# A change to a kernel

A Trainium2 kernel in Tile. Each change is traced through the code before it is run; then its result is given, and at the end why.

## The inputs

From the reference program:

~~~python
D_MODEL = 1024
BATCH = 1
SEQ = 1024
DEPTH = 2
CHUNK = 64
PAST_CHUNKS = 8
BAND = (PAST_CHUNKS + 1) * CHUNK
PAD = PAST_CHUNKS * CHUNK
N_LAYERS_A = DEPTH // 2
N_LAYERS_B = DEPTH - N_LAYERS_A
HEAD_DIM = 64
A_HEADS = D_MODEL // HEAD_DIM
A_WIDTH = A_HEADS * HEAD_DIM
MAX_REL = 128
B_HEADS = D_MODEL // (2 * HEAD_DIM)
B_WIDTH = B_HEADS * 2 * HEAD_DIM
ROT_DIM = HEAD_DIM // 4
ROPE_THETA = 500000.0
Q_BLOCK = 128
RMS_EPS = 1e-6
NEG_INF = -1e30
kernel_name = "yoco_chunked_relpos_diff_attention_trunk"
_drawn_inputs = setup_inputs
def setup_inputs(seed: int = 0) -> dict:
    key = jax.random.key(seed)
    ks = jax.random.split(key, 20)
    f32 = jnp.float32
    nrm = lambda k, shp, s: jax.random.normal(k, shp, f32) * s
    x = jax.random.normal(ks[0], (BATCH, SEQ, D_MODEL), f32)
    offset = jax.random.randint(ks[1], (BATCH, 1), 0, 64, dtype=jnp.int32) * CHUNK
    positions = (offset + jnp.arange(SEQ, dtype=jnp.int32)[None, :]).astype(jnp.int32)
    return {
        "x": x,
        "positions": positions,
        "a_norm_pre": 1.0 + nrm(ks[2], (N_LAYERS_A, D_MODEL), 0.01),
        "a_w_in": nrm(ks[3], (N_LAYERS_A, D_MODEL, 4 * A_WIDTH), D_MODEL ** -0.5),
        "a_rel_bias": nrm(ks[4], (N_LAYERS_A, A_HEADS, 2 * MAX_REL + 1), 0.5),
        "a_w_out": nrm(ks[5], (N_LAYERS_A, A_WIDTH, D_MODEL), A_WIDTH ** -0.5),
        "a_norm_post": 1.0 + nrm(ks[6], (N_LAYERS_A, D_MODEL), 0.01),
        "kv_norm": 1.0 + nrm(ks[7], (D_MODEL,), 0.01),
        "kv_w": nrm(ks[8], (D_MODEL, 2 * B_WIDTH), D_MODEL ** -0.5),
        "b_norm_pre": 1.0 + nrm(ks[9], (N_LAYERS_B, D_MODEL), 0.01),
        "b_w_in": nrm(ks[10], (N_LAYERS_B, D_MODEL, 2 * B_WIDTH), D_MODEL ** -0.5),
        "b_lambda_q1": nrm(ks[11], (N_LAYERS_B, HEAD_DIM), 0.1),
        "b_lambda_k1": nrm(ks[12], (N_LAYERS_B, HEAD_DIM), 0.1),
        "b_lambda_q2": nrm(ks[13], (N_LAYERS_B, HEAD_DIM), 0.1),
        "b_lambda_k2": nrm(ks[14], (N_LAYERS_B, HEAD_DIM), 0.1),
        "b_subln": 1.0 + nrm(ks[15], (N_LAYERS_B, 2 * HEAD_DIM), 0.01),
        "b_w_out": nrm(ks[16], (N_LAYERS_B, B_WIDTH, D_MODEL), B_WIDTH ** -0.5),
        "b_norm_post": 1.0 + nrm(ks[17], (N_LAYERS_B, D_MODEL), 0.01),
    }
def setup_inputs(seed=0):
    import zlib
    import numpy as np
    out = dict(_drawn_inputs(seed))
    spreads = {}
    factors = {'a_norm_pre': 3.009,
     'a_norm_post': 5.557,
     'kv_norm': 7.52,
     'b_norm_pre': 7.511,
     'b_subln': 8.0,
     'b_norm_post': 8.0}
    for name, (base, spread) in spreads.items():
        noise = np.random.default_rng([zlib.crc32(name.encode()), seed]).standard_normal(out[name].shape)
        drawn = base * np.exp(spread * noise) if base else spread * noise
        out[name] = __import__('jax').numpy.asarray(drawn.astype(out[name].dtype))
    for name, factor in factors.items():
        out[name] = (out[name] * factor).astype(out[name].dtype)
    return out
~~~

## The kernel

This version passes the check below.

~~~python
import heapq
import math
from collections import defaultdict
from contextlib import ExitStack
import concourse.bass as bass
import concourse.tile as tile
from concourse import mybir
from concourse.masks import make_identity
from concourse._compat import with_exitstack
F32 = mybir.dt.float32
F32R = mybir.dt.float32r
BF16 = mybir.dt.bfloat16
I32 = mybir.dt.int32
AF = mybir.ActivationFunctionType
ALU = mybir.AluOpType
AX = mybir.AxisListType
PSUM = bass.MemoryType.PSUM
DRAM = bass.MemoryType.DRAM
S = 1024
D = 1024
P = 128
NT = S // P
NC = D // P
AH = 16
NREL = 257
EPS = 1e-6
NEG = -1.0e30
BIG = 3.0e38
LAM_INIT = 0.8 - 0.6 * math.exp(-0.3 * 1)
INV2PI = 1.0 / (2.0 * math.pi)
RMAGIC = 12582912.0
def _split_two_pi(bits, n):
    out, rem = [], 2.0 * math.pi
    for k in range(n):
        e = math.floor(math.log2(abs(rem)))
        q = 2.0 ** (e - bits + 1)
        c = math.floor(rem / q) * q
        out.append(c)
        rem -= c
    out.append(rem)
    return out
TWO_PI_PARTS = _split_two_pi(11, 3)
def bcast_rows(ap, n):
    return ap.broadcast_to([P, n])
class Ticks:
    def __init__(self):
        self.pos = self.seq = 0
        self.pre = defaultdict(list)
        self.post = defaultdict(list)
        self.filler = None
    def at(self, t, fn):
        self.pre[max(t, self.pos)].append(fn)
    def after(self, t, fn):
        self._put(max(t, self.pos), fn, 1)
    def later(self, k, fn, rank=1):
        self._put(self.pos + k, fn, rank)
    def _put(self, t, fn, rank):
        self.seq += 1
        heapq.heappush(self.post[t], (rank, self.seq, fn))
    def tick(self, n):
        todo = self.pre[self.pos]
        while todo:
            todo.pop(0)()
        more = False
        if self.filler is not None:
            for _ in range(n):
                if next(self.filler, self) is self:
                    self.filler = None
                    break
            more = self.filler is not None
        todo = self.post[self.pos]
        while todo:
            heapq.heappop(todo)[2]()
        self.pos += 1
        return more
    def run(self, n, per):
        for _ in range(n):
            self.tick(per)
    def drain(self, per):
        while self.tick(per):
            pass
@with_exitstack
def trunk(ctx, tc, x, positions, a_norm_pre, a_w_in, a_rel_rev, a_w_out, a_norm_post,
          kv_norm, kv_w, b_norm_pre, b_w_in, lq1, lk1, lq2, lk2, b_subln, b_w_out,
          b_norm_post, rope_freq, rope_sign, out):
    nc = tc.nc
    V, A, G, T = nc.vector, nc.scalar, nc.gpsimd, nc.tensor
    dma = nc.sync.dma_start
    adma = nc.scalar.dma_start
    K = Ticks()
    x2 = x[0]
    o2 = out[0]
    w_in_a = a_w_in[0].rearrange("(c p) n -> p c n", p=P)
    w_out_a = a_w_out[0].rearrange("(c p) n -> p c n", p=P)
    w_kv = kv_w.rearrange("(c p) n -> p c n", p=P)
    w_in_b = b_w_in[0].rearrange("(c p) n -> p c n", p=P)
    w_out_b = b_w_out[0].rearrange("(c p) n -> p c n", p=P)
    rel = a_rel_rev[0]
    cp = ctx.enter_context(tc.tile_pool(name="const", bufs=1))
    mp = ctx.enter_context(tc.tile_pool(name="main", bufs=2))
    dp = ctx.enter_context(tc.tile_pool(name="scratch", bufs=1, space=DRAM))
    psS = ctx.enter_context(tc.tile_pool(name="psS", bufs=1, space=PSUM))
    psP = ctx.enter_context(tc.tile_pool(name="psP", bufs=3, space=PSUM))
    psT = ctx.enter_context(tc.tile_pool(name="psT", bufs=2, space=PSUM))
    psV = ctx.enter_context(tc.tile_pool(name="psV", bufs=1, space=PSUM))
    bias_t = [dp.tile([NT + 1, P, 640], F32, name=f"bias_t{h}") for h in range(AH)]
    rev = dp.tile([AH, 383], F32, name="rev")
    skew = [dp.tile([P * 383], F32, name=f"skew{h}") for h in range(AH)]
    otA = [dp.tile([D, 256], F32, name=f"otA{p}") for p in range(4)]
    otB = [dp.tile([D, 256], F32, name=f"otB{p}") for p in range(4)]
    hsc = [dp.tile([P, D], F32, name=f"hsc{t}") for t in range(NT)]
    trig = dp.tile([2, P, S], F32, name="trig")
    R1 = cp.tile([P, 16, 1024], F32R, name="R1")
    R2 = cp.tile([P, 16, 1024], F32R, name="R2")
    ident = cp.tile([P, P], F32, name="ident")
    mhalf = cp.tile([P, 1], F32, name="mhalf")
    mone = cp.tile([P, 1], F32, name="mone")
    halfpi = cp.tile([P, 1], F32, name="halfpi")
    def st():
        return mp.tile([P, 1], F32, tag="st", name="st", bufs=20)
    def acc_tile():
        return psP.tile([P, 512], F32, tag="pp", name="acc")
    def tp_tile():
        return psT.tile([P, 512], F32, tag="tp", name="tp")
    def av_tile():
        return psV.tile([P, 512], F32, tag="av", name="av")
    def inverse(a):
        r = st()
        G.tensor_tensor(out=r, in0=a, in1=mone, op=ALU.pow)
        return r
    def rstd_of(sums, n):
        r = st()
        if len(sums) == 2:
            G.tensor_scalar(out=r, in0=sums[0], scalar1=sums[1], scalar2=1.0 / n, op0=ALU.add, op1=ALU.mult)
            G.tensor_scalar(out=r, in0=r, scalar1=1.0, scalar2=EPS, op0=ALU.mult, op1=ALU.add)
        else:
            G.tensor_scalar(out=r, in0=sums[0], scalar1=1.0 / n, scalar2=EPS, op0=ALU.mult, op1=ALU.add)
        G.tensor_tensor(out=r, in0=r, in1=mhalf, op=ALU.pow)
        return r
    def sumsq(src, dump):
        ss = st()
        A.activation(dump, src, AF.Square, accum_out=ss)
        return ss
    def hi_of(src, hi):
        A.copy(out=hi, in_=src)
    def lo_of(src, hi, lo):
        V.tensor_tensor(out=lo, in0=src, in1=hi.bitcast(F32), op=ALU.subtract)
    def w_dma(view, cols):
        w = mp.tile([P, NC, P], F32, tag="wst", name="wst", bufs=2)
        ins = adma(out=w, in_=view[:, :, cols:cols + P])
        return w, ins
    def w_split(w, gain):
        hi = mp.tile([P, NC, P], F32R, tag="whi", name="whi", bufs=2)
        lo = mp.tile([P, NC, P], F32R, tag="wlo", name="wlo", bufs=2)
        if gain is None:
            G.tensor_scalar(out=hi, in0=w, scalar1=1.0, scalar2=1.0, op0=ALU.mult, op1=ALU.mult)
            K.later(1, lambda: lo_of(w, hi, lo), 2)
        else:
            G.tensor_tensor(out=w, in0=w, in1=gain.unsqueeze(2).broadcast_to([P, NC, P]), op=ALU.mult)
            K.later(2, lambda: hi_of(w, hi))
            K.later(3, lambda: lo_of(w, hi, lo), 2)
        return hi, lo
    class Weights:
        def __init__(self, specs):
            self.specs, self.raw, self.cut, self.loads = specs, {}, {}, []
        def load(self, k):
            if k < len(self.specs):
                self.raw[k], ins = w_dma(*self.specs[k][:2])
                self.loads.append(ins)
        def split(self, k):
            self.load(k + 1)
            self.cut[k] = w_split(self.raw[k], self.specs[k][2])
    def mm_group(w, xT):
        hi, lo = w
        acc = acc_tile()
        for c in range(NC):
            T.matmul(acc, lhsT=hi[:, c, :], rhs=xT(0, c), start=(c == 0), stop=False)
            yield acc
            T.matmul(acc, lhsT=hi[:, c, :], rhs=xT(1, c), start=False, stop=False)
            yield acc
            T.matmul(acc, lhsT=lo[:, c, :], rhs=xT(0, c), start=False, stop=(c == NC - 1))
            yield acc
    ORDER = ((0, 0), (1, 0), (0, 1), (1, 1), (2, 0), (3, 0), (2, 1), (3, 1))
    def proj_stream(W, xT, done):
        seq = [(u, kind, half) for u in range(8) for kind, half in ORDER]
        for n, (u, kind, half) in enumerate(seq):
            m = 0
            for acc in mm_group(W.cut[4 * u + kind], xT(half)):
                m += 1
                if m == 2 and n + 1 < len(seq):
                    k = 4 * seq[n + 1][0] + seq[n + 1][1]
                    if k not in W.cut:
                        W.split(k)
                if m == 24:
                    done(u, kind, half, acc)
                yield
    pcol = cp.tile([P, 8], I32, name="pcol")
    p0 = cp.tile([P, 1], I32, name="p0")
    dma(out=pcol, in_=positions.rearrange("o (p j) -> p (o j)", j=8))
    adma(out=p0, in_=positions[:, 0:1].broadcast_to([P, 1]))
    xts = {}
    def x_load(t):
        if t < 3:
            xts[t] = mp.tile([P, D], F32, tag="h", name="xt", bufs=3)
        elif t == 3:
            xts[t] = mp.tile([P, NC, P], F32, tag="wlo", name="xt", bufs=2).rearrange("p c n -> p (c n)")
        elif t < 7:
            xts[t] = lp.tile([P, D], F32, tag="s", name="xt", bufs=4)
        else:
            xts[t] = lp.tile([P, D], F32, tag="bb", name="xt", bufs=3)
        dma(out=xts[t], in_=x2[t * P:(t + 1) * P, :])
    x_load(0)
    gbc = mp.tile([P, D], F32, tag="gbc", name="gbc", bufs=1)
    dma(out=gbc, in_=a_norm_pre.broadcast_to([P, D]))
    for t in range(1, 4):
        x_load(t)
    WA = Weights([(w_in_a, kc * D + u * P, None) for u in range(8) for kc in (1, 0, 2, 3)])
    make_identity(nc, ident)
    ctx.enter_context(tc.manual_schedule())
    G.memset(mhalf, -0.5)
    G.memset(mone, -1.0)
    G.memset(halfpi, 0.5 * math.pi)
    xr = {}
    def x_rstd(t):
        return rstd_of([sumsq(xts[t], R2[:, 10 + t % 2, :])], D)
    frame = cp.tile([P, 8], I32, name="frame")
    G.iota(frame, pattern=[[1, 8]], base=0, channel_multiplier=8)
    ph = cp.tile([P, 8], I32, name="ph")
    pl = cp.tile([P, 8], I32, name="pl")
    p0h = cp.tile([P, 2], I32, name="p0h")
    dh = cp.tile([P, 8], F32, name="dh")
    dl = cp.tile([P, 8], F32, name="dl")
    p0f = cp.tile([P, 2], F32, name="p0f")
    fr = cp.tile([P, 8], F32, name="fr")
    dev = cp.tile([P, 1], F32, name="dev")
    V.tensor_scalar(out=ph, in0=pcol, scalar1=16, scalar2=None, op0=ALU.arith_shift_right)
    V.tensor_scalar(out=pl, in0=pcol, scalar1=65535, scalar2=None, op0=ALU.bitwise_and)
    V.tensor_scalar(out=p0h[:, 0:1], in0=p0, scalar1=16, scalar2=None, op0=ALU.arith_shift_right)
    V.tensor_scalar(out=p0h[:, 1:2], in0=p0, scalar1=65535, scalar2=None, op0=ALU.bitwise_and)
    V.tensor_copy(out=p0f, in_=p0h)
    V.tensor_copy(out=fr, in_=frame)
    V.tensor_copy(out=dh, in_=ph)
    V.tensor_copy(out=dl, in_=pl)
    V.tensor_scalar(out=dh, in0=dh, scalar1=p0f[:, 0:1], scalar2=65536.0, op0=ALU.subtract, op1=ALU.mult)
    V.scalar_tensor_tensor(out=dl, in0=dl, scalar=p0f[:, 1:2], in1=fr, op0=ALU.subtract, op1=ALU.subtract)
    V.tensor_tensor(out=dl, in0=dl, in1=dh, op=ALU.add)
    V.tensor_tensor(out=dl, in0=dl, in1=dl, op=ALU.mult)
    V.tensor_reduce(out=dev, in_=dl, axis=AX.X, op=ALU.max)
    fps = tp_tile()
    T.transpose(fps[0:1, 0:P], dev, ident)
    flf = cp.tile([1, 1], F32, name="flf")
    fli = cp.tile([1, 1], I32, name="fli")
    V.tensor_reduce(out=flf, in_=fps[0:1, 0:P], axis=AX.X, op=ALU.max)
    V.tensor_scalar(out=flf, in0=flf, scalar1=1.0, scalar2=None, op0=ALU.min)
    V.tensor_copy(out=fli, in_=flf)
    for t in range(2):
        xr[t] = x_rstd(t)
        if t == 0:
            WA.load(0)
    flag = nc.values_load(fli[0:1, 0:1], min_val=0, max_val=1)
    with tc.tile_pool(name="general", bufs=1) as gp, tc.If(flag > 0):
        general_bias(nc, tc, gp, positions, rel, bias_t)
    lp = ctx.enter_context(tc.tile_pool(name="late", bufs=2))
    lsum = cp.tile([P, 2], F32, name="lsum")
    nlam = cp.tile([P, 1], F32, name="nlam")
    sub = cp.tile([P, 1], F32, name="sub")
    kvg = cp.tile([P, NC], F32, name="kvg")
    bng = cp.tile([P, NC], F32, name="bng")
    fq = cp.tile([P, 1], F32, name="fq")
    sg = cp.tile([P, 1], F32, name="sg")
    cells = {}
    def small_loads():
        lt = lp.tile([P, 512], F32, tag="g", name="lt", bufs=4)
        cells["lv"] = lv = lt[:, 0:256].rearrange("p (k n) -> p k n", n=64)
        cells["lprod"] = lt[:, 256:384].rearrange("p (k n) -> p k n", n=64)
        for k, a in enumerate((lq1, lk1, lq2, lk2)):
            dma(out=lv[:, k, :], in_=a.broadcast_to([P, 64]))
        dma(out=sub, in_=b_subln.rearrange("o p -> p o"))
        dma(out=kvg, in_=kv_norm.rearrange("(c p) -> p c", p=P))
        dma(out=bng, in_=b_norm_pre[0].rearrange("(c p) -> p c", p=P))
        dma(out=fq, in_=rope_freq)
        dma(out=sg, in_=rope_sign)
    def small_work():
        lv, lprod = cells["lv"], cells["lprod"]
        V.tensor_tensor(out=lprod, in0=lv[:, 0::2, :], in1=lv[:, 1::2, :], op=ALU.mult)
        V.tensor_reduce(out=lsum, in_=lprod, axis=AX.X, op=ALU.add)
        A.activation(lsum, lsum, AF.Exp)
        V.tensor_scalar(out=nlam, in0=lsum[:, 1:2], scalar1=lsum[:, 0:1], scalar2=-LAM_INIT,
                        op0=ALU.subtract, op1=ALU.add)
        V.tensor_scalar(out=sub, in0=sub, scalar1=0.5 * (1.0 - LAM_INIT), scalar2=None, op0=ALU.mult)
    def bias_table():
        rr_t = lp.tile([P, S], F32, tag="bb", name="rr_t", bufs=3)
        tabr, rr = rr_t[0:AH, 0:NREL], rr_t[0:AH, 512:512 + 383]
        dma(out=tabr, in_=rel)
        def fill():
            V.tensor_scalar(out=rr[:, 0:127], in0=tabr[:, 0:1].broadcast_to([AH, 127]), scalar1=8.0, scalar2=None,
                            op0=ALU.mult)
            V.tensor_scalar(out=rr[:, 127:383], in0=tabr[:, 0:256], scalar1=8.0, scalar2=None, op0=ALU.mult)
            dma(out=rev, in_=rr)
        K.later(6, fill)
    def bias_skew(h):
        dma(out=skew[h].rearrange("(o p x) -> o p x", o=1, x=383),
            in_=rev[h:h + 1].unsqueeze(1).broadcast_to([1, P, 383]))
    def bias_build(h, k):
        def part1():
            b = mp.tile([P, D], F32, tag="h", name="b", bufs=3)
            dma(out=b[:, 384:640], in_=skew[h][127:127 + P * 382].rearrange("(p x) -> p x", x=382)[:, 0:256])
            K.later(4, lambda: part2(b))
        def part2(b):
            V.tensor_copy(out=b[:, 0:384], in_=b[:, 384:385].broadcast_to([P, 384]))
            V.memset(b[64:128, 0:64], NEG)
            V.memset(b[0:64, 576:640], NEG)
            dma(out=bias_t[h][NT], in_=b[:, 0:640])
        K.later(k, lambda: bias_skew(h))
        K.later(k + 4, part1)
    def uT_dst(R, t):
        half, k = t // 4, (t % 4) * P
        return lambda hl, cg: R[:, half * 8 + cg * 4:half * 8 + cg * 4 + 4, hl * 512 + k:hl * 512 + k + P]
    def uT(R):
        return lambda half: lambda hl, c: R[:, half * 8 + c, hl * 512:(hl + 1) * 512]
    def transposed(u, cg, dst):
        pt = tp_tile()
        for k in range(4):
            c = cg * 4 + k
            T.transpose(pt[:, k * P:(k + 1) * P], u[:, c * P:(c + 1) * P], ident)
        pv = pt.rearrange("p (c n) -> p c n", n=P)
        K.later(0, lambda: hi_of(pv, dst(0, cg)))
        K.later(1, lambda: lo_of(pv, dst(0, cg), dst(1, cg)))
    def norm_in(t, k):
        def b():
            xt = xts[t]
            r = x_rstd(t) if t not in xr else xr[t]
            K.later(1, lambda: V.scalar_tensor_tensor(out=xt, in0=xt, scalar=r, in1=gbc,
                                                      op0=ALU.mult, op1=ALU.mult), 0)
            for cg in range(2):
                K.at(K.pos + 2 + cg, lambda cg=cg: transposed(xt, cg, uT_dst(R1, t)))
        K.after(k, b)
    def slots_of(R):
        def qq(half, head):
            return R[:, half * 8 + head, :].rearrange("p (l n) -> p l n", l=2)
        def ks(par, half):
            return R[:, par * 8 + 2 + half, :].rearrange("p (h n) -> p h n", h=2)
        def vv(par, half):
            return R[:, par * 8 + 4 + half, :].rearrange("p (b n) -> p b n", b=4)
        def pt(k):
            return R[:, 14 + k % 2, :].rearrange("p (l n) -> p l n", l=2)
        return qq, ks, vv, pt
    qqA, ksA, vvA, ptA = slots_of(R2)
    qqB, ksB, vvB, ptB = slots_of(R1)
    ptc = [0]
    def halves(m):
        return slice(64 * m, 64 * m + 64), slice(64 - 64 * m, 128 - 64 * m)
    def split_q(src, qq, half, k):
        def lo():
            for m in range(2):
                r, o = halves(m)
                q = qq(half, m)
                lo_of(src[r, :], q[r, 0, :], q[r, 1, :])
                dma(out=q[o].bitcast(F32), in_=q[r].bitcast(F32))
        def hi():
            for m in range(2):
                r, o = halves(m)
                hi_of(src[r, :], qq(half, m)[r, 0, :])
        K.later(k, hi)
        K.later(k + 1, lo)
    def split_k(src, kt, k):
        def hi():
            for m in range(2):
                r, o = halves(m)
                hi_of(src[r, :], kt[r, m, :])
        def lo():
            for m in range(2):
                r, o = halves(m)
                lo_of(src[r, :], kt[r, m, :], kt[o, m, :])
        K.later(k, hi)
        K.later(k + 1, lo)
    def v_tokens(acc, view, hi, lo):
        vt = lp.tile([P, 512], F32, tag="px", name="vt", bufs=3)
        K.later(0, lambda: A.copy(out=vt, in_=acc))
        def tr():
            pt = tp_tile()
            for b in range(4):
                T.transpose(pt[:, b * P:(b + 1) * P], vt[:, b * P:(b + 1) * P], ident)
            pv = view(pt)
            K.later(0, lambda: hi_of(pv, hi))
            K.later(1, lambda: lo_of(pv, hi, lo))
        K.at(K.pos + 2, tr)
    def gate(acc, gl):
        th = lp.tile([P, 512], F32, tag="px", name="th", bufs=3)
        g = lp.tile([P, 512], F32, tag="g", name="g", bufs=4)
        gl.append(g)
        K.later(0, lambda: A.activation(th, acc, AF.Tanh, scale=0.5))
        K.later(1, lambda: V.scalar_tensor_tensor(out=g, in0=th, scalar=1.0, in1=acc, op0=ALU.add, op1=ALU.mult))
    def store(dst, u, ot):
        dma(out=dst[u * P:(u + 1) * P, :], in_=ot)
        stored[dst.name] += 1
    gA = defaultdict(list)
    gB = defaultdict(list)
    def doneA(u, kind, half, acc):
        par = u % 2
        if kind == 0:
            split_k(acc, ksA(par, half), 0)
        elif kind == 2:
            v = vvA(par, half).rearrange("p b (h l n) -> p b h l n", h=2, l=2)
            v_tokens(acc, lambda pt: pt.rearrange("p (b h n) -> p b h n", b=4, h=2),
                     v[:, :, :, 0, :], v[:, :, :, 1, :])
        elif kind == 1:
            split_q(acc, qqA, half, 0)
        else:
            gate(acc, gA[u])
    def qk(qq, ksf, head, i, j0):
        sp = psS.tile([P, 1024], F32, tag="sp", name="sp")
        q = qq(i // 4, head)
        lo_c, hi_c = j0 * P, (i + 1) * P
        for kh in range(2):
            a, b = max(lo_c, kh * 512), min(hi_c, kh * 512 + 512)
            if a >= b:
                continue
            for l in range(2):
                T.matmul(sp[:, a:b], lhsT=q[:, l, (i % 4) * P:(i % 4 + 1) * P],
                         rhs=ksf(kh)[:, head, a - kh * 512:b - kh * 512],
                         start=(l == 0), stop=(l == 1))
        return sp[:, lo_c:hi_c]
    def scores(sp, add, w):
        s = lp.tile([P, 1024], F32, tag="s", name="s", bufs=4)
        mx = st()
        V.tensor_tensor_reduce(out=s[:, 0:w], in0=sp, in1=add, op0=ALU.add,
                               op1=ALU.min, scale=-0.125, scalar=BIG, accum_out=mx)
        return s, mx
    def expo(s, mx, w):
        sums = st()
        A.activation(s[:, 0:w], s[:, 0:w], AF.Exp, bias=mx, scale=-1.0, accum_out=sums)
        return sums
    def attA(u, base):
        par = u % 2
        for sidx in range(8):
            pr, hh = sidx // 2, sidx % 2
            attA_pair(u, par, pr, hh, base + 6 * sidx)
    avs = {}
    def attA_pair(u, par, pr, hh, t0):
        i0, i1 = 2 * pr, 2 * pr + 1
        sm = {}
        def head(i, t):
            j0 = max(0, i - 4)
            w = (i + 1 - j0) * P
            cell = {}
            def load():
                bt = lp.tile([P, 1024], F32, tag="bb", name="bt", bufs=3)
                dma(out=bt[:, 640 - w:640],
                    in_=bias_t[2 * u + hh][bass.ds(flag * (i - NT) + NT, 1)]
                    .rearrange("o p c -> (o p) c")[:, 640 - w:640])
                cell["b"] = bt
            def mm():
                cell["sp"] = qk(qqA, lambda kh: ksA(par, kh), hh, i, j0)
            def red():
                cell["s"], cell["mx"] = scores(cell["sp"], cell["b"][:, 640 - w:640], w)
                sm[i] = (cell["s"], j0)
            def ex():
                sums = expo(cell["s"], cell["mx"], w)
                r = inverse(sums)
                s = cell["s"]
                G.tensor_scalar(out=s[:, 0:w], in0=s[:, 0:w], scalar1=r, scalar2=0.5,
                                op0=ALU.mult, op1=ALU.mult)
            K.after(t - 6, load)
            K.at(t, mm)
            K.after(t, red)
            K.after(t + 1, ex)
        head(i0, t0)
        head(i1, t0 + 3)
        a0, a1 = max(0, i0 - 4), max(0, i1 - 4)
        units = [(j, (i0, i1)) for j in range(a1, i0 + 1)]
        if a0 < a1:
            units.append((a0, (i0,)))
        units.append((i1, (i1,)))
        groups, cur = [], []
        for un in units:
            if sum(len(z[1]) for z in cur) + len(un[1]) > 4:
                groups.append(cur)
                cur = []
            cur.append(un)
        groups.append(cur)
        def batch(b, grp, t):
            def tr():
                tp = tp_tile()
                col = 0
                for j, iis in grp:
                    for i in iis:
                        s, j0 = sm[i]
                        T.transpose(tp[:, col:col + P], s[:, (j - j0) * P:(j - j0 + 1) * P], ident)
                        col += P
                pt = ptA(ptc[0])
                ptc[0] += 1
                K.later(0, lambda: hi_of(tp[:, 0:col], pt[:, 0, 0:col]))
                K.later(1, lambda: lo_of(tp[:, 0:col], pt[:, 0, 0:col], pt[:, 1, 0:col]), 0)
                K.at(K.pos + 3, lambda: av(pt))
            def av(pt):
                if b == 0 and hh == 0:
                    avs[0] = av_tile()
                acc = avs[0]
                col = 0
                for n_, (j, iis) in enumerate(grp):
                    n = P * len(iis)
                    o0 = hh * 256 + (0 if iis[0] == i0 else P)
                    first = b == 0 and n_ == 0
                    last = b == len(groups) - 1 and n_ == len(grp) - 1
                    for l in range(2):
                        T.matmul(acc[:, o0:o0 + n], lhsT=vvA(par, j // 4)[:, j % 4, hh * P:(hh + 1) * P],
                                 rhs=pt[:, l, col:col + n], start=(first and l == 0),
                                 stop=(last and l == 1))
                    col += n
                if last and hh == 1:
                    combine(acc)
            K.at(t, tr)
        def combine(acc):
            tt = lp.tile([P, 256], F32, tag="o", name="tt", bufs=4)
            ot = lp.tile([P, 256], F32, tag="o", name="ot", bufs=4)
            g = gA[u][pr // 2][:, (pr % 2) * 256:(pr % 2 + 1) * 256]
            def c1():
                A.copy(out=tt[0:64, :], in_=acc[64:128, 0:256])
                A.copy(out=tt[64:128, :], in_=acc[0:64, 256:512])
            def c2():
                V.tensor_tensor(out=ot[0:64, :], in0=acc[0:64, 0:256], in1=tt[0:64, :], op=ALU.add)
                V.tensor_tensor(out=ot[64:128, :], in0=acc[64:128, 256:512], in1=tt[64:128, :], op=ALU.add)
            def c3():
                G.tensor_tensor(out=ot, in0=ot, in1=g, op=ALU.mult)
                K.later(1, lambda: store(otA[pr], u, ot))
            K.later(0, c1)
            K.later(1, c2)
            K.later(2, c3)
        for b, grp in enumerate(groups):
            batch(b, grp, t0 + (7, 8, 10)[b])
    def wout(view, R, n, k):
        def chunks(c):
            cs = slice(n * 512, (n + 1) * 512)
            w = mp.tile([P, 2, 512], F32, tag="h", name="w", bufs=3)
            adma(out=w, in_=view[:, c:c + 2, cs])
            hi = R[:, n * 8 + c:n * 8 + c + 2, 0:512]
            lo = R[:, n * 8 + c:n * 8 + c + 2, 512:1024]
            K.later(4, lambda: G.tensor_scalar(out=hi, in0=w, scalar1=1.0, scalar2=1.0,
                                               op0=ALU.mult, op1=ALU.mult))
            K.later(5, lambda: lo_of(w, hi, lo), 2)
        for c in range(0, NC, 2):
            K.after(k + c, lambda c=c: chunks(c))
    stored = defaultdict(int)
    class OutTiles:
        def __init__(self, src):
            self.src, self.raw, self.cut = src, {}, {}
        def load(self, t):
            if t < NT:
                src = self.src[t // 2]
                assert stored[src.name] == 8
                o = mp.tile([P, NC, P], F32, tag="wst", name="oT", bufs=2)
                dma(out=o, in_=src.rearrange("(c p) n -> p c n", p=P)[:, :, (t % 2) * P:(t % 2 + 1) * P])
                self.raw[t] = o
        def split(self, t):
            o = self.raw[t]
            hi = mp.tile([P, NC, P], F32R, tag="whi", name="ohi", bufs=2)
            lo = mp.tile([P, NC, P], F32R, tag="wlo", name="olo", bufs=2)
            G.tensor_scalar(out=hi, in0=o, scalar1=1.0, scalar2=1.0, op0=ALU.mult, op1=ALU.mult)
            K.later(1, lambda: lo_of(o, hi, lo), 0)
            self.cut[t] = (hi, lo)
    OUT = [(0, 0), (1, 0), (0, 1), (1, 1)] + [(t, n) for t in range(2, NT) for n in range(2)]
    def out_stream(O, R, gpost, res, dst, more):
        ys, fin = {}, {}
        for gi, (t, n) in enumerate(OUT):
            hi, lo = O.cut[t]
            y = acc_tile()
            ys[t, n] = y
            m = 0
            for c in range(NC):
                for lhs, l in ((hi, 0), (hi, 1), (lo, 0)):
                    T.matmul(y, lhsT=lhs[:, c, :], rhs=R[:, n * 8 + c, l * 512:(l + 1) * 512],
                             start=(m == 0), stop=(m == 23))
                    m += 1
                    if m == 2:
                        if gi + 1 < len(OUT) and OUT[gi + 1][0] not in O.cut:
                            O.split(OUT[gi + 1][0])
                        if n == 1:
                            h = mp.tile([P, D], F32, tag="h", name="hres", bufs=3)
                            dma(out=h, in_=res(t))
                            fin[t] = h
                    if m == 4 and gi + 2 < len(OUT) and OUT[gi + 2][0] not in O.raw:
                        O.load(OUT[gi + 2][0])
                    if m == 24:
                        if n == 0:
                            ys[t, 0] = early(t, y)
                        else:
                            finish(t, ys[t, 0], y, fin[t], gpost, dst(t), more)
                    yield
    def early(t, y):
        dump = lp.tile([P, 512], F32, tag="px", name="ye", bufs=3)
        ss = sumsq(y, dump)
        if t >= 2:
            return y, ss
        A.copy(out=dump, in_=y)
        return dump, ss
    def finish(t, first, y1, h, gpost, dst, more):
        y0, s0 = first
        z = mp.tile([P, D], F32, tag="h", name="z", bufs=3)
        r = rstd_of([s0, sumsq(y1, z[:, 512:1024])], D)
        def b():
            for k, y in enumerate((y0, y1)):
                cs = slice(k * 512, (k + 1) * 512)
                V.scalar_tensor_tensor(out=z[:, cs], in0=y, scalar=r, in1=gpost[0][:, cs],
                                       op0=ALU.mult, op1=ALU.mult)
        def c():
            V.tensor_tensor(out=h, in0=h, in1=z, op=ALU.add)
            dma(out=dst, in_=h)
            if more is not None:
                more(t, h, z)
        K.later(1, b, 0)
        K.later(2, c, 0)
    def trig_tables(half, step):
        cs = slice(half * 512, (half + 1) * 512)
        ang, n, na = (lp.tile([P, 512], F32, tag=tag, name=tag, bufs=1) for tag in ("sw0", "sw1", "mask"))
        dma(out=ang.bitcast(I32), in_=positions[:, cs].broadcast_to([P, 512]))
        def ts(o, i, s1, s2, op0, op1=None):
            return lambda: V.tensor_scalar(out=o, in0=i, scalar1=s1, scalar2=s2, op0=op0,
                                           **({} if op1 is None else {"op1": op1}))
        def madd(m, c):
            return lambda: V.scalar_tensor_tensor(out=ang, in0=m, scalar=-c, in1=ang, op0=ALU.mult, op1=ALU.add)
        todo = [lambda: V.tensor_copy(out=ang, in_=ang.bitcast(I32)), ts(ang, ang, fq, None, ALU.mult)]
        for rnd in range(2):
            todo.append(ts(n, ang, INV2PI, RMAGIC, ALU.mult, ALU.add))
            todo.append(ts(n, n, -RMAGIC, None, ALU.add))
            if rnd == 0:
                todo.append(ts(na, n, 1.0 / 512.0, RMAGIC, ALU.mult, ALU.add))
                todo.append(ts(na, na, -RMAGIC, 512.0, ALU.add, ALU.mult))
                todo.append(lambda: V.tensor_tensor(out=n, in0=n, in1=na, op=ALU.subtract))
            for c in TWO_PI_PARTS:
                if rnd == 0:
                    todo.append(madd(na, c))
                todo.append(madd(n, c))
        todo.append(ts(ang, ang, math.pi, -math.pi, ALU.min, ALU.max))
        todo.append(ts(n, ang, -1.0, None, ALU.mult))
        todo.append(lambda: V.tensor_tensor(out=n, in0=n, in1=ang, op=ALU.min))
        todo.append(lambda: A.activation(n, n, AF.Sin, bias=halfpi, scale=1.0))
        todo.append(lambda: A.activation(ang, ang, AF.Sin))
        todo.append(lambda: dma(out=trig[0, :, cs], in_=n))
        todo.append(ts(ang, ang, sg, None, ALU.mult))
        todo.append(lambda: dma(out=trig[1, :, cs], in_=ang))
        for k, f in enumerate(todo):
            K.later(3 + step * k, f, 2)
    rot = {}
    def layer_b_tiles():
        for k, nm in enumerate(("cos", "sin")):
            rot[nm] = lp.tile([P, S], F32, tag="bb", name=nm, bufs=3)
            dma(out=rot[nm], in_=trig[k])
        rot["mask"] = mask = lp.tile([P, S], BF16, tag="mask", name="mask", bufs=1)
        G.memset(mask, 0.0)
        G.memset(mask[0:64, S - 64:S], NEG)
        for k in range(2):
            rot[k] = lp.tile([P, 512], F32, tag=f"sw{k}", name=f"sw{k}", bufs=1)
            G.memset(rot[k], 0.0)
    swc = [0]
    def rope(acc, half, then):
        cs = slice(half * 512, (half + 1) * 512)
        xs = lp.tile([P, 512], F32, tag="px", name="xs", bufs=3)
        w = rot[swc[0] % 2]
        swc[0] += 1
        def a():
            A.copy(out=xs, in_=acc)
            for m in (0, 64):
                dma(out=w[m:m + 8, :], in_=xs[m + 8:m + 16, :])
                dma(out=w[m + 8:m + 16, :], in_=xs[m:m + 8, :])
        K.later(0, a)
        K.later(2, lambda: G.tensor_tensor(out=xs, in0=xs, in1=rot["cos"][:, cs], op=ALU.mult))
        K.later(3, lambda: G.tensor_tensor(out=w, in0=w, in1=rot["sin"][:, cs], op=ALU.mult))
        K.later(6, lambda: V.tensor_tensor(out=xs, in0=xs, in1=w, op=ALU.add))
        then(xs, 7)
    def doneB(u, kind, half, acc):
        par = u % 2
        if kind == 0:
            rope(acc, half, lambda xs, k: split_k(xs, ksB(par, half), k))
        elif kind == 2:
            v = vvB(par, half).rearrange("p b (l n) -> p b l n", l=2)
            v_tokens(acc, lambda pt: pt.rearrange("p (b n) -> p b n", b=4), v[:, :, 0, :], v[:, :, 1, :])
        elif kind == 1:
            rope(acc, half, lambda xs, k: split_q(xs, qqB, half, k))
        else:
            gate(acc, gB[u])
    def attB(u, base):
        par = u % 2
        for i in range(NT):
            attB_block(u, par, i, base + 6 * i)
    def attB_block(u, par, i, t0):
        w = (i + 1) * P
        cell = {}
        def part(m, t):
            def mm():
                cell["sp"] = qk(qqB, lambda kh: ksB(par, kh), m, i, 0)
            def red():
                cell[m] = scores(cell["sp"], rot["mask"][:, S - w:S], w)
            def ex():
                cell[m, "sum"] = expo(*cell[m], w)
            K.at(t, mm)
            K.after(t, red)
            K.after(t + 1, ex)
        def norm():
            cell["r0"] = inverse(cell[0, "sum"])
            r1 = inverse(cell[1, "sum"])
            cell["nc"] = st()
            G.tensor_scalar(out=cell["nc"], in0=cell[0, "sum"], scalar1=r1, scalar2=nlam,
                            op0=ALU.mult, op1=ALU.mult)
        def mix():
            s0, s1 = cell[0][0], cell[1][0]
            V.scalar_tensor_tensor(out=s0[:, 0:w], in0=s1[:, 0:w], scalar=cell["nc"], in1=s0[:, 0:w],
                                   op0=ALU.mult, op1=ALU.add)
        part(0, t0)
        part(1, t0 + 3)
        K.after(t0 + 5, norm)
        K.after(t0 + 6, mix)
        nbat = (i + 4) // 4
        def batch(b, t):
            j0 = 4 * b
            nb = min(4, i + 1 - j0)
            def tr():
                tp = tp_tile()
                s0 = cell[0][0]
                for k in range(nb):
                    T.transpose(tp[:, k * P:(k + 1) * P], s0[:, (j0 + k) * P:(j0 + k + 1) * P], ident)
                pt = ptB(ptc[0])
                ptc[0] += 1
                K.later(0, lambda: hi_of(tp[:, 0:nb * P], pt[:, 0, 0:nb * P]))
                K.later(1, lambda: lo_of(tp[:, 0:nb * P], pt[:, 0, 0:nb * P], pt[:, 1, 0:nb * P]), 0)
                K.at(K.pos + 3, lambda: av(pt))
            def av(pt):
                if b == 0:
                    if i % 2 == 0:
                        avs[0] = av_tile()
                acc = avs[0][:, (i % 2) * 256:(i % 2) * 256 + 256]
                for k in range(nb):
                    for l in range(2):
                        T.matmul(acc, lhsT=pt[:, l, k * P:(k + 1) * P], rhs=vvB(par, b)[:, k, :],
                                 start=(j0 + k == 0 and l == 0), stop=(j0 + k == i and l == 1))
                if b == nbat - 1:
                    close(acc)
            K.at(t, tr)
        def close(acc):
            tt = lp.tile([P, 256], F32, tag="o", name="tt", bufs=4)
            r0 = cell["r0"]
            def c2():
                V.scalar_tensor_tensor(out=tt[:, 0:P], in0=acc[:, 0:P], scalar=r0, in1=tt[:, 0:P],
                                       op0=ALU.mult, op1=ALU.add)
            def c3():
                cell["r"] = rstd_of([sumsq(tt[:, 0:P], tt[:, P:256])], P)
            def c4():
                V.tensor_scalar(out=tt[:, P:256], in0=tt[:, 0:P], scalar1=cell["r"], scalar2=None, op0=ALU.mult)
            def c5():
                if i % 2 == 0:
                    avs["o"] = acc_tile()
                T.transpose(avs["o"][:, (i % 2) * P:(i % 2 + 1) * P], tt[:, P:256], ident)
                if i % 2 == 1:
                    K.later(0, c6)
            def c6():
                pr = i // 2
                ot = lp.tile([P, 256], F32, tag="o", name="ot", bufs=4)
                V.scalar_tensor_tensor(out=ot, in0=avs["o"][:, 0:256], scalar=sub,
                                       in1=gB[u][pr // 2][:, (pr % 2) * 256:(pr % 2 + 1) * 256],
                                       op0=ALU.mult, op1=ALU.mult)
                store(otB[pr], u, ot)
            K.later(0, lambda: A.activation(tt[:, 0:P], acc[:, P:256], AF.Copy, scale=r0))
            K.later(1, c2)
            K.later(2, c3)
            K.later(4, c4)
            K.at(K.pos + 6, c5)
        for b in range(nbat):
            batch(b, t0 + 8 + b)
    gpost = {}
    def load_gpost(src):
        g = mp.tile([P, D], F32, tag="gbc", name="gbc", bufs=1)
        dma(out=g, in_=src.broadcast_to([P, D]))
        gpost[0] = g
    def next_norm(t, h, z):
        def a():
            r = rstd_of([sumsq(h, z)], D)
            K.later(1, lambda: A.activation(z, h, AF.Copy, scale=r))
        K.later(1, a)
        for cg in range(2):
            K.at(K.pos + 4 + 2 * cg, lambda cg=cg: transposed(z, cg, uT_dst(R2, t)))
    WB = Weights([(w, off + u * P, gn) for u in range(8)
                  for w, off, gn in ((w_kv, 0, kvg), (w_in_b, 0, bng), (w_kv, D, kvg), (w_in_b, D, bng))])
    OA, OB = OutTiles(otA), OutTiles(otB)
    def tile_of(ap):
        return lambda t: ap[t * P:(t + 1) * P, :]
    FILL = 4
    START = 7
    IDLE_A, IDLE_B = 2, 8
    out_a = START + 384 + IDLE_A
    start_b = out_a + 96
    out_b = start_b + 384 + IDLE_B
    def program():
        yield from proj_stream(WA, uT(R1), doneA)
        for _ in range(FILL * IDLE_A):
            yield
        yield from out_stream(OA, R1, gpost, tile_of(x2), lambda t: hsc[t], next_norm)
        yield from proj_stream(WB, uT(R2), doneB)
        for _ in range(FILL * IDLE_B):
            yield
        yield from out_stream(OB, R2, gpost, lambda t: hsc[t], tile_of(o2), None)
    K.after(3, lambda: WA.split(0))
    bias_table()
    for t in range(4, 8):
        x_load(t)
    for t in range(4):
        norm_in(t, t)
    for t in range(4, 8):
        norm_in(t, START + 3 * (t - 4) - 1)
    for h in range(AH):
        K.after(START + (1 if h < 2 else 48 * (h // 2) + 8 * (h % 2) - 12), lambda h=h: bias_build(h, 0))
    for u in range(8):
        attA(u, START + 48 * u + 24)
        attB(u, start_b + 48 * u + 24)
    K.after(START + 14, small_loads)
    K.after(START + 28, small_work)
    for half in range(2):
        K.after(START + 60 + 80 * half, lambda half=half: trig_tables(half, 2))
    K.after(START + 40, lambda: load_gpost(a_norm_post))
    K.after(start_b + 40, lambda: load_gpost(b_norm_post))
    K.after(start_b - 8, lambda: WB.load(0))
    K.after(start_b - 6, layer_b_tiles)
    K.after(start_b - 5, lambda: WB.split(0))
    for O, w, R, t0, lead in ((OA, w_out_a, R1, out_a, 6), (OB, w_out_b, R2, out_b, 7)):
        idle = IDLE_A if O is OA else IDLE_B
        wout(w, R, 0, t0 - idle - 15)
        wout(w, R, 1, t0 - idle - 3)
        K.after(t0 - lead, lambda O=O: O.load(0))
        K.after(t0 - lead + 1, lambda O=O: O.load(1))
        K.after(t0 - 3, lambda O=O: O.split(0))
    K.run(START, 0)
    K.filler = program()
    K.drain(FILL)
    K.run(20, 0)
def general_bias(nc, tc, gp, positions, rel, bias_t):
    V = nc.vector
    dma = nc.sync.dma_start
    kk = gp.tile([P, S], I32, name="kk")
    k2 = gp.tile([P, S], I32, name="k2")
    kh = gp.tile([P, S], F32, name="kh")
    kl = gp.tile([P, S], F32, name="kl")
    qi = gp.tile([P, 24], I32, name="qi")
    pq = gp.tile([P, 16], F32, name="pq")
    idx = gp.tile([P, 640], F32, name="idx")
    msk = gp.tile([P, 640], F32, name="msk")
    acc = gp.tile([P, 4, 640], F32, name="acc")
    tab = gp.tile([P, 4, NREL], F32, name="tab")
    cnt = gp.tile([P, 1], F32, name="cnt")
    dma(out=kk, in_=positions.broadcast_to([P, S]))
    V.tensor_scalar(out=k2, in0=kk, scalar1=16, scalar2=None, op0=ALU.arith_shift_right)
    V.tensor_copy(out=kh, in_=k2)
    V.tensor_scalar(out=k2, in0=kk, scalar1=65535, scalar2=None, op0=ALU.bitwise_and)
    V.tensor_copy(out=kl, in_=k2)
    dma(out=qi[:, 0:8], in_=positions.rearrange("o (i p) -> p (o i)", p=P))
    V.tensor_scalar(out=qi[:, 8:16], in0=qi[:, 0:8], scalar1=16, scalar2=None, op0=ALU.arith_shift_right)
    V.tensor_scalar(out=qi[:, 16:24], in0=qi[:, 0:8], scalar1=65535, scalar2=None, op0=ALU.bitwise_and)
    V.tensor_copy(out=pq, in_=qi[:, 8:24])
    for hg in range(0, AH, 4):
        dma(out=tab, in_=rel[hg:hg + 4, :].unsqueeze(0).broadcast_to([P, 4, NREL]))
        for i in range(NT):
            n = min(i + 1, 5) * P
            k0, c0 = (i + 1) * P - n, 640 - n
            ix, mk = idx[:, c0:640], msk[:, c0:640]
            V.tensor_scalar(out=ix, in0=kh[:, k0:k0 + n], scalar1=pq[:, i:i + 1], scalar2=65536.0,
                            op0=ALU.subtract, op1=ALU.mult)
            V.scalar_tensor_tensor(out=ix, in0=kl[:, k0:k0 + n], scalar=pq[:, 8 + i:9 + i], in1=ix,
                                   op0=ALU.subtract, op1=ALU.add)
            V.tensor_scalar(out=ix, in0=ix, scalar1=128.0, scalar2=-128.0, op0=ALU.min, op1=ALU.max)
            V.tensor_scalar(out=ix, in0=ix, scalar1=128.0, scalar2=None, op0=ALU.add)
            V.memset(acc[:, :, c0:640], 0.0)
            V.memset(cnt, 0.0)
            with tc.For_i(0, NREL, 1) as t:
                V.tensor_scalar(out=mk, in0=ix, scalar1=cnt, scalar2=8.0, op0=ALU.is_equal, op1=ALU.mult)
                V.tensor_scalar(out=cnt, in0=cnt, scalar1=1.0, scalar2=None, op0=ALU.add)
                for h in range(4):
                    V.scalar_tensor_tensor(out=acc[:, h, c0:640], in0=mk, scalar=tab[:, h, bass.ds(t, 1)],
                                           in1=acc[:, h, c0:640], op0=ALU.mult, op1=ALU.add)
            for h in range(4):
                if i >= 4:
                    V.memset(acc[64:128, h, 0:64], NEG)
                V.memset(acc[0:64, h, 576:640], NEG)
                dma(out=bias_t[hg + h][i, :, c0:640], in_=acc[:, h, c0:640])
_INS = ["x", "positions", "a_norm_pre", "a_w_in", "a_rel_bias", "a_w_out", "a_norm_post",
        "kv_norm", "kv_w", "b_norm_pre", "b_w_in", "b_lambda_q1", "b_lambda_k1",
        "b_lambda_q2", "b_lambda_k2", "b_subln", "b_w_out", "b_norm_post"]
def _rope_constants():
    import numpy as np
    half = 8
    inv = np.power(np.float32(500000.0), -np.arange(half, dtype=np.float32) * np.float32(2.0) / np.float32(16)).astype(np.float32)
    f = np.zeros((P, 1), np.float32)
    s = np.zeros((P, 1), np.float32)
    for m in (0, 64):
        f[m:m + 8, 0] = inv
        f[m + 8:m + 16, 0] = inv
        s[m:m + 8, 0] = -1.0
        s[m + 8:m + 16, 0] = 1.0
    return f, s
def kernel(**inputs):
    import numpy as np
    import concourse.bacc as bacc
    from concourse.bass_utils import run_bass_kernel_spmd
    nc = bacc.Bacc("TRN2", target_bir_lowering=False, num_devices=1, dynamic_dma_scratch_size=1024)
    arrays, args = {}, []
    def add(name, a):
        a = np.ascontiguousarray(a)
        arrays[f"in_{name}_dram"] = a
        args.append(nc.dram_tensor(f"in_{name}_dram", a.shape, mybir.dt.from_np(a.dtype), kind="ExternalInput").ap())
    for name in _INS:
        a = np.asarray(inputs[name])
        if name == "a_rel_bias":
            a = a[:, :, ::-1]
        add(name, a)
    freq, sign = _rope_constants()
    add("rope_freq", freq)
    add("rope_sign", sign)
    args.append(nc.dram_tensor("out_0_dram", (1, S, D), F32, kind="ExternalOutput").ap())
    with tile.TileContext(nc) as tc:
        trunk(tc, *args)
    r = run_bass_kernel_spmd(nc, [arrays], core_ids=[0])
    return r.results[0]["out_0_dram"]
~~~

## The check

Each version is built for the chip and then run in the instruction-level simulator with its race detector on. The run must end, and the outputs must be finite and agree with the reference within bounds. A version can fail by a data race, a semaphore race, a deadlock, NaN or inf, wrong values, a read of memory that it has not written, or a refusal by the build. The simulator fills memory that was never written with NaN and refuses most reads of bytes that still belong to an earlier tile. Tile gives a tile its slot at its first write; tiles of one tag take their slots in the order in which the code first writes them, while other ready work may be reordered; a deadlock over slots is found when the kernel is built.

## Change 1, to the kernel above

~~~diff
--- before.py
+++ after.py
@@ -88,6 +88,7 @@
     dma = nc.sync.dma_start
     adma = nc.scalar.dma_start
     K = Ticks()
+    START = 7
     x2 = x[0]
     o2 = out[0]
     w_in_a = a_w_in[0].rearrange("(c p) n -> p c n", p=P)
@@ -297,7 +298,7 @@
                             op0=ALU.mult)
             V.tensor_scalar(out=rr[:, 127:383], in0=tabr[:, 0:256], scalar1=8.0, scalar2=None, op0=ALU.mult)
             dma(out=rev, in_=rr)
-        K.later(6, fill)
+        K.later(START, fill)
     def bias_skew(h):
         dma(out=skew[h].rearrange("(o p x) -> o p x", o=1, x=383),
             in_=rev[h:h + 1].unsqueeze(1).broadcast_to([1, P, 383]))
@@ -318,8 +319,8 @@
         return lambda hl, cg: R[:, half * 8 + cg * 4:half * 8 + cg * 4 + 4, hl * 512 + k:hl * 512 + k + P]
     def uT(R):
         return lambda half: lambda hl, c: R[:, half * 8 + c, hl * 512:(hl + 1) * 512]
-    def transposed(u, cg, dst):
-        pt = tp_tile()
+    def transposed(u, cg, dst, spare=False):
+        pt = acc_tile() if spare else tp_tile()
         for k in range(4):
             c = cg * 4 + k
             T.transpose(pt[:, k * P:(k + 1) * P], u[:, c * P:(c + 1) * P], ident)
@@ -333,7 +334,7 @@
             K.later(1, lambda: V.scalar_tensor_tensor(out=xt, in0=xt, scalar=r, in1=gbc,
                                                       op0=ALU.mult, op1=ALU.mult), 0)
             for cg in range(2):
-                K.at(K.pos + 2 + cg, lambda cg=cg: transposed(xt, cg, uT_dst(R1, t)))
+                K.at(K.pos + 2 + t // 4 + cg, lambda cg=cg: transposed(xt, cg, uT_dst(R1, t), t < 4 and cg))
         K.after(k, b)
     def slots_of(R):
         def qq(half, head):
@@ -784,7 +785,6 @@
     def tile_of(ap):
         return lambda t: ap[t * P:(t + 1) * P, :]
     FILL = 4
-    START = 7
     IDLE_A, IDLE_B = 2, 8
     out_a = START + 384 + IDLE_A
     start_b = out_a + 96
@@ -805,7 +805,7 @@
     for t in range(4):
         norm_in(t, t)
     for t in range(4, 8):
-        norm_in(t, START + 3 * (t - 4) - 1)
+        norm_in(t, START + 3 * (t - 4) - 3)
     for h in range(AH):
         K.after(START + (1 if h < 2 else 48 * (h // 2) + 8 * (h % 2) - 12), lambda h=h: bias_build(h, 0))
     for u in range(8):
~~~

### Trace

1. The diff, in order.
- `START = 7` moves to the top of `trunk`.
- `K.later(6, fill)` becomes `K.later(START, fill)`: tile `rr_t` (tag `bb`), DRAM `rev`.
- `transposed` gains `spare`, which takes `acc_tile()` (tag `pp`, 3 PSUM banks) instead of `tp_tile()` (tag `tp`, 2 banks).
- `norm_in` transposes at `K.pos + 2 + t // 4 + cg`, with spare set to `t < 4 and cg`.
- The late `START = 7` is removed.
- For t of 4 to 7, `norm_in` starts at `START + 3 * (t - 4) - 3` instead of `- 1`.

2. Is `START` bound for every reader? `bias_table` is a closure over `trunk`'s local and is called near the end. `out_a`, `K.run(START, 0)` and the loops follow the new line. One binding remains, value 7.

3. Does `fill` still precede the readers of `rev`? `bias_table()` is called at `K.pos` 0, so `fill` lands in `post[7]`. The first reader comes from `K.after(START + 1, ...)` for h = 0 and 1: `bias_build` in `post[8]`, then `K.later(0, lambda: bias_skew(h))` in the same tick. The write of `rev` is traced at tick 7 and its read at tick 8, so a tracked dependency joins them. The slot of `rr_t` is next wanted by the `bt` loads: the first is at tick 31 - 6 = 25 and takes the third `bb` slot, while later ones reuse slots after tick 7. Closed.

4. Which calls take a spare tile? For t < 4, cg 0 gives 0 and cg 1 gives 1; for t >= 4 the value is False. `next_norm` passes nothing. So four `pp` tiles appear. With `norm_in(t, t)`, `b` runs in `post[t]`, the scaling in `post[t+1]`, cg 0 in `pre[t+2]` and cg 1 in `pre[t+3]`. The spare tiles are written at ticks 3, 4, 5 and 6.

5. Can `pp` run out or lock? `hi_of` reads a spare tile in the same tick's post and `lo_of` one tick later. The fourth tile (tick 6) needs the first (tick 3), whose last read is in `post[4]`. The first projection accumulator (tick 7) needs the tile of tick 4, last read in `post[5]`. The second (tick 13) needs that of tick 5; the third (tick 19) needs that of tick 6, last read in `post[7]`. Every release is emitted before its waiter, so no queue waits on something behind it.

6. Is a `pp` bank a legal target? Shape [P, 512] F32 is one bank, the same as `tp`, and PE writes while ACT and VectorE read. Stale bits are no concern: each accumulator begins with `start=(c == 0)`, and the Trainium skill's PSUM page states that a first matmul clears the bank's bits and overwrites.

7. Is half 0 of `R1` ready at tick 7? t = 3: cg 0 at tick 5 (hi `post[5]`, lo `post[6]`); cg 1 at tick 6 (hi `post[6]`, lo `post[7]`). At 4 matmuls per tick, tick 7 touches chunks 0 and 1 only. Chunk 4 begins at matmul 13, tick 10, after `post[7]`.

8. Second set, t = 4 to 7: `b` runs in `post[4]`, `post[7]`, `post[10]`, `post[13]`; scaling one tick later; transposes at 7+3j and 8+3j. Scaling in `post[5+3j]` precedes the transpose in `pre[7+3j]`. For t = 7 the transposes are at 16 and 17, the last lo in `post[18]`. Group 2, the first with half 1, starts at tick 19, so every producer is traced earlier.

9. Does `tp` with two banks hold? Its order is `fps`, ticks 2, 3, 4, 5, then 7, 8, 10, 11, 13, 14, 16, 17. The tile at 7 reuses that of tick 4, read until `post[5]`; the tile at 8 reuses that of tick 5, read until `post[6]`; 10 reuses 7, read until `post[8]`. Value transposes start past tick 31. All ordered.

10. Does the earlier `sumsq` of t = 4 at `post[4]` meet unwritten data or a cycle? `x_load(4)` is traced before any tick, so the DMA is an earlier writer. ACT may stall on it, yet that DMA waits on nothing from ticks 4 onward. The dump `R2[:, 10 + t % 2, :]` is not used by `ksA` until u = 1. The `wlo` slot of `xts[3]` is wanted at tick 8, after its last transpose at tick 6. Tag `h` is next written at tick 12.

11. Weighing: no step found a read ahead of its writer or a slot wait behind its own release. The riskiest new access is the spare `pp` bank handed to the first accumulator; `K.later(1, lambda: lo_of(pv, dst(0, cg), dst(1, cg)))` is its last read, emitted before the reuse. A pass is expected.

Verdict before the run: it passes the check (chance of passing: 92 in 100).

### Result

The version passed the check.

## Why change 1 passed

A near version read memory that it had not written, or went out of bounds:

~~~text
RuntimeError: Attempt to read data for sbuf tensor R1_125 (id: 6) accessed memory that's partially uninitialized
~~~

From that version to this one:

~~~diff
--- before.py
+++ after.py
@@ -806,5 +806,5 @@
         norm_in(t, t)
     for t in range(4, 8):
-        norm_in(t, START + 3 * (t - 4) - 1)
+        norm_in(t, START + 3 * (t - 4) - 3)
     for h in range(AH):
         K.after(START + (1 if h < 2 else 48 * (h // 2) + 8 * (h % 2) - 12), lambda h=h: bias_build(h, 0))
~~~

The narrow place was the second half of `R1`, filled by `norm_in` for t = 4 to 7. The deciding rule comes from the code: `tick` runs `pre`, then the filler's four matmuls, then `post`. A 24-matmul group takes six ticks, so group 2, the first with half 1, starts at tick 19. Its second matmul is `rhs=xT(1, c)` with c = 0, the low part of chunk 0.

Here `norm_in(t, START + 3 * (t - 4) - 3)` puts t = 7 in `post[13]`. With `K.pos + 2 + t // 4 + cg` its transposes are at ticks 16 and 17, and `lo_of` follows in `post[17]` and `post[18]`, before tick 19.

With `- 1` the near version starts t = 7 in `post[15]`; its transposes are at 18 and 19, and the low part of chunks 0 to 3 is written in `post[19]`, after tick 19's matmuls. Only the last 128 of 512 columns are missing, which fits "partially uninitialized" on `R1`. The message names no instruction, so this reader is the likely one. The kernel before the change also had `- 1`, but without `t // 4`: transposes at 17 and 18, chunk 0 low in `post[18]`.

On a chip. No chip run of this version is shown, and a pass in the simulator leaves that open.

The trace in hindsight. Step 8 decided it: t = 7 transposed at ticks 16 and 17, last low write in `post[18]`, group 2 at tick 19; a recount gives the same. Step 11 named the spare `pp` bank as the riskiest access, while the near version failed at the place step 8 closed. The pass settles, for the simulator, the `pp` and `tp` slot orders of steps 5 and 9, the `rev` order of step 3 and the early `sumsq` of step 10. No step rested on left-out lines.

To carry over. When a change delays a producer in a hand-made tick schedule, recount the last producer's final write (here `lo_of`, one tick after the transpose) against the first matmul that reads it, including whether that tick's matmuls are traced before its `post` work.
